# A change to a kernel

A Trainium2 kernel in raw Bass. Each change is traced through the code before it is run; then its result is given, and at the end why.

## The inputs

From the reference program:

~~~python
D_MODEL = 1024
BATCH = 1
SEQ = 256
DEPTH = 2
CHUNK = 64
N_A_LAYERS = DEPTH // 2
N_B_LAYERS = DEPTH - N_A_LAYERS
EPS = 1e-6
MA_HEADS = 8
MA_QK = 64
MA_V = D_MODEL // MA_HEADS
MA_CONV = 4
MA_QK_COLS = 2 * MA_HEADS * MA_QK
MA_PROJ = MA_QK_COLS + 2 * D_MODEL + 2 * MA_HEADS
SB_HEADS = 16
SB_DIM = D_MODEL // SB_HEADS
SB_BLOCK = 128
PEER_HEADS = 8
PEER_NKEYS = 128
PEER_EXPERTS = PEER_NKEYS * PEER_NKEYS
PEER_QDIM = 256
PEER_TOPK = 16
PEER_BLOCK = 128
PLE_DIM = 256
N_MIXERS = 2
D_FF = 2816
FFN_HALF = 0.5
MLA_HEADS = 16
MLA_Q_RANK = 512
MLA_KV_RANK = 256
MLA_NOPE = 64
MLA_ROPE = 32
MLA_V = 64
ROPE_THETA = 10000.0
FOX_HEADS = 16
FOX_HEAD_DIM = 64
Q_BLOCK = 128
N_MLA_LAYERS = (DEPTH + N_MIXERS - 1) // N_MIXERS
N_FOX_LAYERS = DEPTH // N_MIXERS
_drawn_inputs = setup_inputs
def setup_inputs(seed=0):
    out = dict(first_inputs(seed))
    for name, value in second_inputs(seed + 1).items():
        if name != "x":
            out[name + "_2"] = value
    return out
def setup_inputs(seed=0):
    import zlib
    import numpy as np
    out = dict(_drawn_inputs(seed))
    spreads = {}
    factors = {'ada_b': 3.315,
     'norm_mix_g': 6.409,
     'norm_ffn_g': 4.495,
     'ma_hnorm_g': 7.991,
     'kv_ada_b': 8.0,
     'kv_norm_g': 8.0,
     'k_norm_g': 8.0,
     'sb_q_norm_g': 8.0,
     'mla_g_q_lat_2': 3.612,
     'mla_g_qn_2': 3.76,
     'mla_g_kn_2': 3.477,
     'fox_g_qn_2': 3.949,
     'fox_g_kn_2': 3.056,
     'g_ple_2': 5.648}
    for name, (base, spread) in spreads.items():
        noise = np.random.default_rng([zlib.crc32(name.encode()), seed]).standard_normal(out[name].shape)
        drawn = base * np.exp(spread * noise) if base else spread * noise
        out[name] = __import__('jax').numpy.asarray(drawn.astype(out[name].dtype))
    for name, factor in factors.items():
        out[name] = (out[name] * factor).astype(out[name].dtype)
    return out
~~~

## The kernel

This version passes the check below. Parts that the changes do not touch are left out, as marked.

~~~python
import math
from contextlib import ExitStack
import numpy as np
import concourse.bass as bass
from concourse import mybir
F32 = mybir.dt.float32
F32R = mybir.dt.float32r
I32 = mybir.dt.int32
U32 = mybir.dt.uint32
ALU = mybir.AluOpType
ACT = mybir.ActivationFunctionType
AX = mybir.AxisListType
P = 128
S = 256
NT = S // P
D = 1024
KD = D // P
TW = 512
EPS = 1e-6
HUGE = 3.0e38
MH, MQK, MV = 8, 64, 128
SH, SD = 16, 64
PH, PK, PTOP = 8, 128, 16
PSLOTS = PH * PTOP
# ... lines 25 to 31 left out
RING = 6
UNIT = 2 * TW
PAIRS = 3
AHEAD = 1
ROWS = 12
def build(nc, d):
    ctx = ExitStack()
    with ctx:
        def sb(name, shape, dt=F32):
            return ctx.enter_context(nc.sbuf_tensor("sb_" + name, shape, dt))
        def sem(name):
            return ctx.enter_context(nc.semaphore(name))
        X = sb("x", [P, NT, D])
# ... lines 45 to 47 left out
        XTF = nc.alloc_sbuf_tensor_at("sb_xT_whole", [P, 2 * KD * S], F32, offset=xt_at)
        MOD = sb("mod", [P, 6 * D])
        GAIN = sb("gain", [P, 2, D])
        w_at = nc.sbuf_base
        W = sb("w", [P, RING, UNIT])
        WL = nc.alloc_sbuf_tensor_at("sb_w_lo", [P, RING, UNIT], F32R, offset=w_at)
# ... lines 54 to 61 stand in the diff
        ident = sb("ident", [P, P])
        ones = sb("ones", [P, P])
        after = sb("after", [P, P])
        before = sb("before", [P, P])
# ... lines 66 to 70 left out
        ccol = sb("ccol", [P, KD])
# ... lines 72 to 81 left out
        ARENA = 18432
        arena_at = nc.sbuf_base
        A = sb("arena", [P, ARENA])
        AR = nc.alloc_sbuf_tensor_at("sb_arena_r", [P, ARENA], F32R, offset=arena_at)
        PS = ctx.enter_context(nc.psum_tensor("ps", [P, 8, TW], F32))
        def part(start, *shape, of=None):
            n = int(np.prod(shape))
            assert start + n <= ARENA, (start, shape)
            v = (A if of is None else of)[:, start:start + n]
            if len(shape) == 2:
                v = v.rearrange("p (a b) -> p a b", b=shape[1])
            elif len(shape) == 3:
                v = v.rearrange("p (a b c) -> p a b c", b=shape[1], c=shape[2])
# ... lines 95 to 121 stand in the diff
            return lambda t, j: ("copy", dst[:, t, j * width:(j + 1) * width])
# ... lines 123 to 125 left out
        def peer(layer):
            model_norm(f"norm_ffn_g{layer}", mod(3), mod(4))
# ... lines 128 to 144 stand in the diff
        m_h = part(8208, NT, D)
        stage("linearT", weights="ma_w_qk", tiles=2, dst=m_qk)
# ... lines 147 to 156 stand in the diff
        s_kv = part(0, NT, 2 * D)
# ... lines 158 to 220 left out
        bias_loaded = sem("bias_loaded")
# ... lines 222 to 224 left out
        w_loaded = [sem(f"w_loaded{q}") for q in range(RING)]
        unit_used = sem("unit_used")
        hi_ready = sem("hi_ready")
        lo_ready = sem("lo_ready")
        names = ["bank_ready", "bank_free0", "bank_free1", "rms_ready", "h_ready", "sq_ready", "sum_ready", "scaled_ready",
# ... lines 230 to 234 left out
                 "hidden_silu", "hidden_raw", "hidden_hi", "hidden_ready",
# ... lines 236 to 249 stand in the diff
                n = (4 if isinstance(st["dst"], tuple) else 2) * st["tiles"]
                c = dict(bank_ready=3 * st["tiles"], turned_taken0=n, turned_taken1=n)
# ... lines 252 to 267 left out
            elif k == "mlstm":
                c = dict(decay_spread=MH, exponent_ready=MH, exp_ready=MH, scores_ready=MH, probs_ready=MH,
                         pv_ready=MH, pv_taken=MH)
# ... lines 271 to 284 stand in the diff
                         probs_ready=n, pv_ready=n, pv_taken=n)
# ... lines 286 to 291 left out
            elif k == "rope":
                c = dict(angles_ready=1, sines_ready=1)
# ... lines 294 to 300 stand in the diff
        split_before = 0
        for st in STAGES:
            base.append(dict(running))
# ... lines 304 to 318 stand in the diff
                after_["split_before"] = min(AHEAD, after_["units"])
        def at(st, name, n=0):
            return base[st["n"]][name] + n
        def loaded(st, t, kind, n):
            r = (2 * t + kind) * PSLOTS + n
            whole = 2 * NT * PSLOTS * st["gather0"]
            return row_loaded[r % ROWS], 16 * (rows_before(r % ROWS, whole) + r // ROWS + 1)
# ... lines 326 to 331 stand in the diff
        def leave(eng):
            eng.drain().then_inc(stage_done, 1)
        QUERY = (part(0, 16, S, of=AR), part(4096, 16, S, of=AR))
        def picking(tiles, score, cand, hot, rest):
            n, at_ = len(tiles), [0]
            def more(*shape):
                size = n * int(np.prod(shape))
                x = rest[:, at_[0]:at_[0] + size]
                at_[0] += size
                if len(shape) == 1:
                    return x.rearrange("p (t a) -> p t a", t=n)
                if len(shape) == 2:
                    return x.rearrange("p (t a b) -> p t a b", t=n, b=shape[1])
                return x.rearrange("p (t a b c) -> p t a b c", t=n, b=shape[1], c=shape[2])
            return dict(tiles=tiles, score=score, cand=cand, hot=hot,
                        top=more(PH, 2, PTOP), top_at=more(PH, 2, PTOP).bitcast(U32), top_atf=more(PH, 2, PTOP),
                        best=more(PH, PTOP), best_at=more(PH * PTOP).bitcast(U32),
                        row=more(PH * PTOP).bitcast(U32), col=more(PH * PTOP).bitcast(U32),
                        rowf=more(PH * PTOP), colf=more(PH * PTOP),
                        exp_row=more(PH * PTOP), exp_col=more(PH * PTOP), sums=more(PH))
        def four(x, b, c):
            return x.rearrange("p (t b c) -> p t b c", b=b, c=c)
# ... lines 354 to 365 stand in the diff
        WIDE = part(12288, 32, 4, 32)
# ... lines 367 to 416 left out
        def used(pos, turn=0):
            return RING + pos + 1 + turn * RING
        def split_hi(act, st, q, turn=0):
# ... lines 420 to 422 left out
        def upper_part(act, st, q, turn=0):
# ... lines 424 to 426 left out
        def split_lo(dve, st, q, turn=0):
# ... lines 428 to 430 left out
        def lower_part(eng, e, st, q, turn=0):
# ... lines 432 to 437 left out
        def _(sp):
            sp.dma_start(X[:, :, :], d["x"]).then_inc(inputs_loaded, 16)
            def load(st, n, pos, turn):
                sp.wait_ge(unit_used, turn * RING + pos + 1)
                src = d[st["weights"]][n] if isinstance(n, int) else \
                    d[st["weights"]][bass.ds(n, 1)].rearrange("a p n -> (a p) n")
                sp.dma_start(W[:, pos % RING, 0:st["floats"]], src).then_inc(w_loaded[pos % RING], 16)
            for st in STAGES:
                units, pos = st["units"], st["unit0"]
                turns = units // RING if units >= 2 * RING else 0
                if turns:
                    with sp.Fori(0, turns) as i:
                        for q in range(RING):
# ... lines 451 to 456 stand in the diff
        @block.gpsimd
        def _(pool):
# ... lines 459 to 483 left out
# ... lines 484 to 490 stand in the diff
                    pool.wait_ge(SEM[name], count)
                    pool.sem_inc(SEM["claimed"], 1)
                def fetch(t, kind, n):
# ... lines 494 to 498 left out
                    pool.indirect_dma_start(
                        ROW[:, r % ROWS, :], None, v_dram if kind else u_dram,
                        bass.IndirectOffsetOnAxis(ap=(LISTED if kind else EXPERT)[:, t, n:n + 1], axis=0)
# ... lines 502 to 508 stand in the diff
                    for n in range(PSLOTS):
                        fetch(t, 1, n)
            def headnorm(st):
                k, hd, heads = st["gain"], st["hd"], st["heads"]
                pool.wait_ge(gain_loaded[k % 2], 16 * (k // 2 + 1))
                pool.wait_ge(SEM["scaled_ready"], at(st, "scaled_ready", 1))
# ... lines 515 to 538 stand in the diff
# ... lines 539 to 555 left out
        def _(pe):
# ... lines 557 to 560 left out
            def keep_warm(products, bank=7):
                for _ in range(products):
                    mm(PS[:, bank, :], warm[:, 0:P], warm[:, :], start=True, stop=True)
# ... lines 564 to 567 left out
            def moving(st, q, turn, lhs, kc, width, halves, free):
                per = kc // 2
                for u in range(per):
                    w = [x[:, 0:2 * width].rearrange("p (k n) -> p k n", n=width)
                         for x in unit_of(st, q * per + u, turn)]
                    for t in range(halves):
                        if u == 0 and free is not None:
                            pe.wait_ge(SEM[f"bank_free{t}"], at(st, f"bank_free{t}", q - PAIRS + 1) + free)
# ... lines 576 to 579 left out
                        if t == halves - 1:
                            ins.then_inc(unit_used, 1)
                        elif u == per - 1:
                            ins.then_inc(SEM["bank_ready"], 1)
            def linear(st):
# ... lines 585 to 619 stand in the diff
                        w = [x.rearrange("p (k n) -> p k n", n=TW) for x in unit_of(st, j * KD // 2 + u)]
# ... lines 621 to 636 left out
            def gates(st):
                groups = st["groups"]
                for g in range(groups):
                    w = [x.rearrange("p (k n) -> p k n", n=P) for x in unit_of(st, g)]
                    for k in range(KD):
                        for n, (a, c) in enumerate(PASSES):
                            ins = mm(PS[:, g, 0:S], w[c][:, k, :], XT[a][:, k, :], start=k + n == 0,
# ... lines 644 to 649 stand in the diff
                        ins = tr(PS[:, 3, t * MH:(t + 1) * MH], g_floor[0:MH, t * P:(t + 1) * P], ident[0:MH, 0:MH])
                    ins.then_inc(SEM["rowsT_ready"], 1)
            def transposes(st, jobs):
                n = 0
                for src, chunks, width, _ in jobs:
                    for t in range(NT):
                        if st["kind"] == "norm":
                            pe.wait_ge(SEM["h_ready"], at(st, "h_ready", t + 1))
                        for c0 in range(0, chunks, 4):
# ... lines 659 to 663 left out
# ... lines 664 to 669 stand in the diff
                    pe.wait_ge(fetched, 16 * st["fetched"])
# ... lines 671 to 677 stand in the diff
                q_of = lambda h: m_conv[(h % 2) * MQK:(h % 2 + 1) * MQK, h // 2, :]
                k_of = lambda h: m_conv[(h % 2) * MQK:(h % 2 + 1) * MQK, MH // 2 + h // 2, :]
# ... lines 680 to 689 left out
# ... lines 690 to 696 stand in the diff
# ... lines 697 to 701 left out
            def subkeys(st):
                keep_warm(8)
                w = [x[:, 0:2 * PK].rearrange("p (k n) -> p k n", n=PK) for x in unit_of(st, 0)]
                for t in range(NT):
                    for b in range(16):
# ... lines 707 to 709 left out
                        if b % 4 == 3:
# ... lines 711 to 717 stand in the diff
# ... lines 718 to 812 left out
            def ffn(st):
# ... lines 814 to 823 left out
                def down(q, f, turn, lap):
# ... lines 825 to 832 left out
                    ins.then_inc(unit_used, 1)
# ... lines 834 to 841 left out
# ... lines 842 to 849 stand in the diff
# ... lines 850 to 853 left out
        def _(act):
            f = nc.scalar.activation
            def load_gain(n):
# ... lines 857 to 869 stand in the diff
            def linear(st):
# ... lines 871 to 875 left out
                for j in range(st["tiles"]):
# ... lines 877 to 894 left out
                for j in range(st["tiles"]):
# ... lines 896 to 905 left out
            def log_sigmoid_in(m, pre, a, e):
# ... lines 907 to 910 left out
                f(e[0:m, :], e[0:m, :], ACT.Ln, bias=1.0).then_inc(SEM["log_out"], 1)
            def gates(st):
# ... lines 913 to 915 left out
                act.wait_ge(unit_used, used(st["unit0"] + st["groups"] - 1))
                if st["groups"] == 2:
                    f(g_i[0:MH, :], PS[0:MH, 0, 0:S], ACT.Identity, bias=bias8[0:MH, 0:1])
# ... lines 919 to 924 stand in the diff
# ... lines 925 to 949 left out
            def norm(st):
                if st["gain"] + 1 < len(gains):
                    load_gain(st["gain"] + 1)
                if st["n"] == 1:
                    act.wait_ge(inputs_loaded, 16 * 5)
                w = st["width"]
                for t in range(NT):
                    f(st["dst"](t), st["src"](t), ACT.Square, accum_out=ss[:, t:t + 1])
# ... lines 958 to 963 stand in the diff
# ... lines 964 to 967 left out
                def roots(side):
                    act.wait_ge(SEM["sum_ready"], at(st, "sum_ready", NT * (side + 1)))
                    f(rms[:, side * m:(side + 1) * m], ss[:, side * m:(side + 1) * m], ACT.Sqrt,
                      scale=1.0 / st["hd"], bias=eps[:, 0:1]).then_inc(SEM["rms_ready"], 1)
                for side, (src, _, _) in enumerate(st["sides"]):
                    for t in range(NT):
                        if side:
                            act.wait_ge(SEM["sum_ready"], at(st, "sum_ready", t + 1))
                        f(sq[:, t, 0:n], heads_of(src, t, n), ACT.Square).then_inc(SEM["sq_ready"], 1)
# ... lines 977 to 984 stand in the diff
                load_table(ACT.Exp)
# ... lines 986 to 991 stand in the diff
                    for b in range(0, 4, 2):
# ... lines 993 to 1036 stand in the diff
                    f(GELU[:, t, :], DOTS[:, t, :], ACT.Gelu).then_inc(SEM["gelu_ready"], 1)
            def stick(st):
# ... lines 1039 to 1055 left out
            def softmax(st):
                probs, probT = soft_bufs(st)
                load_table(ACT.Exp)
                for g in range(AH // HG):
# ... lines 1060 to 1068 left out
                    for n in (0, 2):
                        act.wait_ge(SEM["probsT_ready"], at(st, "probsT_ready", 3 * g + n + 1))
                        f(probT[:, n * TW:(n + 1) * TW], PS[:, 3 + n, :], ACT.Copy).then_inc(SEM["probsT_taken0"], 1)
            def ffn(st):
                def hidden(fb, i):
                    b = fb % 2
                    act.wait_ge(unit_used, used(st["unit0"] + (1 if fb == 0 else 3 * fb), i))
                    f(f_gate[:, b, :], PS[:, b, 0:S], ACT.Silu).then_inc(SEM["hidden_silu"], 1)
                    act.wait_ge(SEM["hidden_raw"], at(st, "hidden_raw", fb + 1) + 2 * i)
                    f(f_hidden[0][:, b, :], f_raw[:, b, :], ACT.Copy).then_inc(SEM["hidden_hi"], 1)
                ffn_schedule(act, lambda q, i: split_hi(act, st, q, i), hidden)
# ... lines 1080 to 1091 stand in the diff
                enter(act, st)
# ... lines 1093 to 1103 left out
        def _(dve):
# ... lines 1105 to 1120 stand in the diff
                    split_lo(dve, st, q)
                for j in range(st["tiles"]):
# ... lines 1123 to 1147 left out
                for j in range(st["tiles"]):
# ... lines 1149 to 1291 left out
                def take(h):
                    b = h % 2
                    dve.wait_ge(SEM["pv_ready"], at(st, "pv_ready", h + 1))
                    num = PS[:, 4 + b, :].rearrange("p (t n) -> p t n", t=2)
                    den = m_den.rearrange("p (a b) -> p a b", a=4)
                    cp(den[:, 0, 0:2].unsqueeze(2), num[:, :, MV:MV + 1])
                    dve.drain()
                    stt(den[:, 1, 0:2], den[:, 0, 0:2], -1.0, den[:, 0, 0:2], ALU.mult, ALU.max)
                    dve.drain()
                    tt(den[:, 2, 0:2].unsqueeze(2), den[:, 1, 0:2].unsqueeze(2), m_floor[:, :, h:h + 1], ALU.max)
                    dve.drain()
                    v.reciprocal(den[:, 3, 0:2], den[:, 2, 0:2])
                    dve.drain()
                    for t in range(NT):
                        ts(m_h[:, t, h * MV:(h + 1) * MV], num[:, t, 0:MV], den[:, 3, t:t + 1], None, ALU.mult)
                    dve.drain().then_inc(SEM["pv_taken"], 1)
# ... lines 1308 to 1351 left out
            def best_halves(b):
                every = [(t, h, p) for t in range(len(b["tiles"])) for h in range(PH) for p in range(2)]
                best16([b["score"][:, t, 2 * h + p, :] for t, h, p in every],
                       [b["top"][:, t, h, p, :] for t, h, p in every],
                       [b["top_at"][:, t, h, p, :] for t, h, p in every])
            def best_pairs(b):
                cp(b["top_atf"], b["top_at"])
                for t in range(len(b["tiles"])):
                    tt(b["cand"][:, t, :, :].rearrange("p h (a b) -> p h a b", b=PTOP),
                       b["top"][:, t, :, 0, :].unsqueeze(3).to_broadcast(full),
                       b["top"][:, t, :, 1, :].unsqueeze(2).to_broadcast(full), ALU.add)
                dve.drain()
                both = [(t, h) for t in range(len(b["tiles"])) for h in range(PH)]
                best16([b["cand"][:, t, h, :] for t, h in both], [b["best"][:, t, h, :] for t, h in both],
                       [b["best_at"][:, t, h * PTOP:(h + 1) * PTOP] for t, h in both])
            def chosen(st, b):
                tiles = b["tiles"]
# ... lines 1369 to 1392 left out
                dve.wait_ge(SEM["top_exp"], at(st, "top_exp", 1))
# ... lines 1394 to 1397 left out
# ... lines 1398 to 1407 stand in the diff
# ... lines 1408 to 1428 left out
                for t in range(NT):
# ... lines 1430 to 1436 stand in the diff
                dve.wait_ge(SEM["mixed"], at(st, "mixed", 1))
# ... lines 1438 to 1450 left out
                def take(g):
                    dve.wait_ge(SEM["pv_ready"], at(st, "pv_ready", g + 1))
                    cp(H[:, :, g * 256:(g + 1) * 256], PS[:, 6, :].rearrange("p (t n) -> p t n", t=2)
                       ).then_inc(SEM["pv_taken"], 1)
# ... lines 1455 to 1559 left out
            def ffn(st):
# ... lines 1561 to 1569 left out
                dve.wait_ge(SEM["mixed"], at(st, "mixed", 1))
# ... lines 1571 to 1577 stand in the diff
# ... lines 1578 to 1667 left out
~~~

## The check

Each version is built for the chip and then run in the instruction-level simulator with its race detector on. The run must end, and the outputs must be finite and agree with the reference within bounds. A version can fail by a data race, a semaphore race, a deadlock, NaN or inf, wrong values, a read of memory that it has not written, or a refusal by the build. The simulator fills memory that was never written with NaN and refuses most reads of bytes that still belong to an earlier tile.

## Change 1, to the kernel above

~~~diff
--- before.py
+++ after.py
@@ -54,8 +54,8 @@
         wh_at = nc.sbuf_base
         WH = sb("w_hi", [P, RING, UNIT], F32R)
         WHF = nc.alloc_sbuf_tensor_at("sb_w_hi_whole", [P, RING * UNIT], F32, offset=wh_at)
-        OUTGOING = WHF[:, 0:PAIRS * TW].rearrange("p (a b) -> p a b", b=TW)
-        PARTIAL = WHF[:, PAIRS * TW:(PAIRS + 2) * TW].rearrange("p (a b) -> p a b", b=TW)
+        GATE0 = WHF[:, 5 * UNIT:6 * UNIT]
+        KVMOD = sb("kvmod", [P, 2 * D])
         warm = sb("warm", [P, TW], F32R)
         groups_sum = sb("groups_sum", [P, P])
         own_column = sb("own_column", [P, 32, 32])
@@ -95,27 +95,33 @@
             elif len(shape) == 4:
                 v = v.rearrange("p (a b c e) -> p a b c e", b=shape[1], c=shape[2], e=shape[3])
             return v
-        GATE0 = XTF[:, 0:D]
-        KVMOD = XTF[:, KD * S:KD * S + 2 * D]
+        BIAS = part(13952, TW)
+        PARTIAL = part(14464, 2, TW)
+        CHUNKS = 28
+        def modulation(c):
+            if c < 24:
+                at_ = c % 12 * TW
+                return MOD[:, at_:at_ + TW], c % 12 in (2, 3, 8, 9)
+            return KVMOD[:, (c - 24) * TW:(c - 23) * TW], c >= 26
         STAGES = []
         def stage(kind, **kw):
             kw["kind"] = kind
             kw["n"] = len(STAGES)
             STAGES.append(kw)
         gains = []
-        def norm(src, width, gain, shift=None, scale=None, dst=None):
+        def norm(src, width, gain, shift=None, scale=None, dst=None, ada=()):
             gains.append((gain, width))
-            stage("norm", src=src, width=width, gain=len(gains) - 1, shift=shift, scale=scale,
+            stage("norm", ada=ada, src=src, width=width, gain=len(gains) - 1, shift=shift, scale=scale,
                   dst=dst or (lambda t: H[:, t, 0:width]))
         def turn(jobs, decay=False, fetched=0):
             stage("turn", jobs=jobs, decay=decay, fetched=fetched)
         def linear(name, kc, tiles, width, out, fetch=None):
             stage("linear", weights=name, kc=kc, tiles=tiles, width=width, out=out, fetch=fetch)
-        def headnorm(heads, hd, *sides, times=None):
-            stage("headnorm", heads=heads, hd=hd, sides=sides, gain=len(gains), times=times)
+        def headnorm(heads, hd, *sides, times=None, ada=()):
+            stage("headnorm", heads=heads, hd=hd, sides=sides, gain=len(gains), times=times, ada=ada)
             gains.extend((gain, heads * hd if times is not None else hd) for _, gain, _ in sides)
-        def model_norm(gain, shift=None, scale=None):
-            norm(lambda t: X[:, t, :], D, gain, shift, scale)
+        def model_norm(gain, shift=None, scale=None, ada=()):
+            norm(lambda t: X[:, t, :], D, gain, shift, scale, ada=ada)
         def mod(i):
             return MOD[:, i * D:(i + 1) * D]
         def copy_to(dst, width=TW):
@@ -128,17 +134,14 @@
             stage("linearT", weights=f"peer_w_q{layer}", tiles=4,
                   dst=(part(0, 16, S, of=AR), part(4096, 16, S, of=AR)))
             stage("subkeys", layer=layer, weights=f"sub_keys{layer}")
-            if layer == 0:
-                stage("topk", layer=0, weights="ada_w1", bias="ada_b1", tiles=16)
-            else:
-                stage("topk", layer=1)
+            stage("topk", layer=layer, ada=range(16, 24) if layer == 0 else ())
             stage("gather", layer=layer)
             stage("mix_in", gate=GATE0 if layer == 0 else mod(5))
         def ffn(name, gain):
             model_norm(gain)
             stage("ffn", weights=name)
-        stage("ada", weights="ada_w0", bias="ada_b0", tiles=12, dst=MOD, scales=(1, 4))
-        model_norm("norm_mix_g0", mod(0), mod(1))
+        stage("ada", ada=range(0, 4))
+        model_norm("norm_mix_g0", mod(0), mod(1), ada=(4, 5))
         m_qk, m_conv = part(0, 8, S), part(2048, 8, S)
         m_v = part(4096, NT, MH, MV + 1)
         m_o = part(6160, NT, D)
@@ -147,10 +150,10 @@
         stage("linear", weights="ma_w_vo", kc=KD, tiles=4, width=TW,
               out=lambda t, j: ("copy by ACT", m_v[:, t, 4 * j:4 * j + 4, 0:MV]) if j < 2
               else ("sigmoid", m_o[:, t, (j - 2) * TW:(j - 1) * TW]))
-        stage("gates", weights="ma_w_g", groups=2, m=MH)
-        stage("conv")
-        stage("mlstm")
-        headnorm(MH, MV, (m_h, "ma_hnorm_g", 1.0), times=m_o)
+        stage("gates", weights="ma_w_g", groups=2, m=MH, ada=(6, 7, 8))
+        stage("conv", ada=(9, 10, 11))
+        stage("mlstm", ada=(12, 13, 14, 15, 24, 25))
+        headnorm(MH, MV, (m_h, "ma_hnorm_g", 1.0), times=m_o, ada=(26, 27))
         turn([(lambda t, k: m_h[:, t, k * P:(k + 1) * P], KD, P, XT)])
         linear("ma_w_out", KD, 2, TW, residual(mod(2)))
         peer(0)
@@ -236,14 +239,22 @@
                  "angles_ready", "sines_ready", "top_shifted", "top_exp", "picked",
                  "expert_free", "mix_free", "dots_ready", "gelu_ready", "weights_ready", "list_turned", "listed",
                  "weights_turned", "wide_ready",
-                 "parts_ready", "whole_ready", "claimed", "outgoing_free", "mixed"]
+                 "parts_ready", "whole_ready", "whole_taken", "claimed", "mixed"]
         SEM = {n: sem(n) for n in names}
         row_loaded = [sem(f"row_loaded{q}") for q in range(ROWS)]
         def counts(st):
             k = st["kind"]
             c = {}
+            n = len(st.get("ada", ()))
+            if n:
+                c = dict(parts_ready=n, whole_ready=n, whole_taken=n)
+            c.update(own_counts(st))
+            return c
+        def own_counts(st):
+            k = st["kind"]
+            c = {}
             if k == "ada":
-                c = dict(bank_free0=st["tiles"], parts_ready=st["tiles"], whole_ready=st["tiles"])
+                return c
             elif k == "linear":
                 c = dict(bank_ready=st["tiles"], bank_free0=st["tiles"], bank_free1=st["tiles"])
             elif k == "linearT":
@@ -271,14 +282,12 @@
             elif k == "subkeys":
                 c = dict(bank_ready=7)
             elif k == "topk":
-                c = dict(top_shifted=1, top_exp=1, picked=2 if "tiles" in st else 1, bank_free0=st.get("tiles", 0), parts_ready=st.get("tiles", 0),
-                         whole_ready=st.get("tiles", 0), outgoing_free=st.get("tiles", 0))
+                c = dict(top_shifted=1, top_exp=1, picked=1)
             elif k == "gather":
                 n = NT * PSLOTS
                 c = dict(expert_free=n, mix_free=n, dots_ready=NT, gelu_ready=NT, weights_ready=NT, list_turned=NT,
                          listed=NT, weights_turned=NT, wide_ready=4 * NT, mixed=1)
-                if st["layer"] == 1:
-                    c.update(top_shifted=1, top_exp=1, picked=1)
+                c.update(top_shifted=1, top_exp=1, picked=1)
             elif k == "stick":
                 n = SH // HG
                 c = dict(scores_ready=n, scores_taken=n, soft_ready=n, log_in=n, between_ready=n, exponent_ready=n, exp_ready=n,
@@ -294,7 +303,7 @@
             return c
         base = []
         running = {n: 0 for n in names}
-        running.update(sines_ready=1, outgoing_free=PAIRS)
+        running.update(sines_ready=1)
         units_before = 0
         gathers_before = 0
         norms_before = 0
@@ -304,15 +313,16 @@
             for n_, v_ in counts(st).items():
                 running[n_] += v_
             st["unit0"] = units_before
-            st["units"] = {"ada": st.get("tiles", 0) * KD // 2, "topk": st.get("tiles", 0) * KD // 2, "linear": st.get("tiles", 0) * st.get("kc", 0) // 2,
+            st["units"] = {"linear": st.get("tiles", 0) * st.get("kc", 0) // 2,
                            "linearT": st.get("tiles", 0) * KD // 2, "gates": st.get("groups", 0), "subkeys": 1,
                            "ffn": 3 * FB}.get(st["kind"], 0)
             st["floats"] = {"linear": 2 * st.get("width", 0), "subkeys": 2 * PK}.get(st["kind"], UNIT)
-            units_before += st["units"]
+            st["ada0"] = units_before + st["units"]
+            units_before += st["units"] + len(st.get("ada", ())) * KD // 2
             st["gather0"] = gathers_before
             gathers_before += st["kind"] == "gather"
             st["split0"] = split_before
-            split_before += 0 if st["kind"] in ("topk", "ada") else st["units"]
+            split_before += st["units"]
         for st, after_ in zip(STAGES, STAGES[1:] + [{}]):
             st["next"] = after_ if st["kind"] in ("norm", "turn") and after_.get("units") else None
             if st["next"]:
@@ -326,6 +336,8 @@
         def rows_before(slot, whole):
             per = 2 * NT * PSLOTS
             return whole // per * (per // ROWS + (slot < per % ROWS))
+        def spare_banks(st):
+            return [(6, 7)] if st["kind"] == "mlstm" else [(4, 5), (6, 7)]
         def enter(eng, st):
             if st["n"]:
                 eng.wait_ge(stage_done, 4 * st["n"])
@@ -354,12 +366,11 @@
         SCORE = part(8192, NT, 16, PK)
         CAND = part(0, NT, PH, PTOP * PTOP)
         HOT = part(4096, PH, PTOP, PTOP)
-        PICK_BOTH = picking((0, 1), SCORE, CAND, HOT, A[:, 12288:16384])
-        PICK_FIRST = picking((0,), SCORE[:, 0:1], CAND[:, 0:1], HOT, A[:, 12288:16384])
+        PICK_FIRST = picking((0,), SCORE[:, 0:1], CAND[:, 0:1], HOT, A[:, 10240:12288])
         PICK_LATE = picking((1,), four(XTF[:, 0:2048], 16, PK), four(XTF[:, 2048:4096], PH, PTOP * PTOP),
                             WHF[:, 0:2048].rearrange("p (h a b) -> p h a b", a=PTOP, b=PTOP), WHF[:, 2048:4096])
         def score_of(st, t):
-            return PICK_LATE["score"][:, 0] if st["layer"] == 1 and t == 1 else SCORE[:, t]
+            return PICK_LATE["score"][:, 0] if t == 1 else SCORE[:, t]
         GATE = part(18176, NT, PSLOTS)
         EXPERT = part(17920, NT, PSLOTS).bitcast(I32)
         ROW = part(0, ROWS, D)
@@ -451,6 +462,13 @@
                             load(st, i * RING + q, pos + q, i)
                 for q in range(turns * RING, units):
                     load(st, q, pos + q, 0)
+                for n, c in enumerate(st.get("ada", ())):
+                    for u in range(KD // 2):
+                        pos = st["ada0"] + 4 * n + u
+                        sp.wait_ge(unit_used, pos + 1)
+                        sp.dma_start(W[:, pos % RING, :],
+                                     d["ada_w0"][4 * c + u] if c < 12 else d["ada_w1"][4 * (c - 12) + u]
+                                     ).then_inc(w_loaded[pos % RING], 16)
             sp.wait_ge(stage_done, 4 * len(STAGES))
             sp.dma_start(d["out"], X[:, :, :]).then_inc(stored, 16)
             sp.wait_ge(stored, 16)
@@ -484,7 +502,6 @@
             pool.affine_select(out=causal[:, :], in_=causal[:, :], compare_op=ALU.is_ge, fill=-HUGE,
                                base=P, pattern=[[-1, S]], channel_multiplier=1)
             pool.drain().then_inc(consts_ready, 1)
-            pool.drain().then_inc(SEM["outgoing_free"], PAIRS)
             def gather(st):
                 u_dram, v_dram = d[f"peer_u{st['layer']}"], d[f"peer_v{st['layer']}"]
                 def claim(name, count):
@@ -502,7 +519,7 @@
                     ).then_inc(row_loaded[r % ROWS], 16)
                 for t in range(NT):
                     if t == 1:
-                        claim("picked", at(st, "picked", 1) if st["layer"] else at(st, "picked"))
+                        claim("picked", at(st, "picked", 1))
                     for n in range(PSLOTS):
                         fetch(t, 0, n)
                     claim("listed", at(st, "listed", t + 1))
@@ -515,24 +532,10 @@
                 for t in range(NT):
                     x = heads_of(st["sides"][0][0], t, heads * hd).rearrange("p (h e) -> p h e", e=hd)
                     pool.tensor_tensor(x, x, GAIN[:, k % 2, 0:hd].unsqueeze(1).to_broadcast([P, heads, hd]), ALU.mult)
-            def topk(st):
-                def take(j, lap, dst):
-                    pool.wait_ge(SEM["bank_free0"], at(st, "bank_free0", j + 1) + lap)
-                    pool.tensor_tensor(dst, dst, OUTGOING[:, j % PAIRS, :], ALU.add
-                                       ).then_inc(SEM["outgoing_free"], 1)
-                own = 6 * D // TW
-                pool.wait_ge(bias_loaded, 16 * 4)
-                with pool.Fori(0, own // PAIRS) as i:
-                    for j in range(PAIRS):
-                        take(j, i * PAIRS, MOD[:, bass.ds(i * (PAIRS * TW) + j * TW, TW)])
-                for j in range(own, st["tiles"]):
-                    take(j, 0, KVMOD[:, (j - own) * TW:(j - own + 1) * TW])
             for st in STAGES:
                 enter(pool, st)
                 if st["kind"] == "gather":
                     gather(st)
-                elif st["kind"] == "topk" and "tiles" in st:
-                    topk(st)
                 elif st["kind"] == "headnorm" and len(st["sides"]) == 2:
                     headnorm(st)
                 elif st.get("decay") and st["kind"] == "turn":
@@ -585,35 +588,41 @@
                 for j in range(st["tiles"]):
                     moving(st, j, 0, lambda a, k, t: XT[a][:, k, t * P:(t + 1) * P], st["kc"], st["width"], NT,
                            0 if j >= PAIRS else None)
-            def vector_times(st, tiles):
-                def parts(j):
-                    for u in range(KD // 2):
-                        pos = st["unit0"] + 4 * j + u
-                        pe.wait_ge(w_loaded[pos % RING], (pos // RING + 1) * 16)
-                        w = W[:, pos % RING, :].rearrange("p (k n) -> p k n", n=TW)
-                        for k in range(2):
-                            kk = 2 * u + k
-                            g = kk % 4
-                            ins = mm(PS[32 * g:32 * g + 32, 2 * (j % PAIRS), :],
-                                     ccol[:, kk:kk + 1].to_broadcast([P, 32]), w[:, k, :], start=kk < 4, stop=kk >= 4)
-                        ins.then_inc(unit_used, 1)
-                def whole(j):
-                    if j >= PAIRS:
-                        pe.wait_ge(SEM["bank_free0"], at(st, "bank_free0", j - PAIRS + 1))
-                    pe.wait_ge(SEM["parts_ready"], at(st, "parts_ready", j + 1))
-                    mm(PS[:, 2 * (j % PAIRS) + 1, :], groups_sum[:, :], PARTIAL[:, j % 2, :], start=True, stop=True
-                       ).then_inc(SEM["whole_ready"], 1)
-                parts(0)
-                for j in range(1, tiles):
-                    parts(j)
-                    whole(j - 1)
-                whole(tiles - 1)
+            def products(st, n):
+                pairs = spare_banks(st)
+                bank, c = pairs[n % len(pairs)][0], st["ada"][n]
+                if n >= len(pairs):
+                    pe.wait_ge(SEM["parts_ready"], at(st, "parts_ready", n - len(pairs) + 1))
+                mm(PS[0:32, bank, :], ident[0:CHUNKS, c:c + 1].to_broadcast([CHUNKS, 32]), BIAS[0:CHUNKS, :],
+                   start=True, stop=False)
+                for u in range(KD // 2):
+                    pos = st["ada0"] + 4 * n + u
+                    pe.wait_ge(w_loaded[pos % RING], (pos // RING + 1) * 16)
+                    w = W[:, pos % RING, :].rearrange("p (k n) -> p k n", n=TW)
+                    for k in range(2):
+                        kk = 2 * u + k
+                        g = kk % 4
+                        ins = mm(PS[32 * g:32 * g + 32, bank, :], ccol[:, kk:kk + 1].to_broadcast([P, 32]), w[:, k, :],
+                                 start=kk in (1, 2, 3), stop=kk >= 4)
+                    ins.then_inc(unit_used, 1)
+            def whole(st, n):
+                pairs = spare_banks(st)
+                if n >= len(pairs):
+                    pe.wait_ge(SEM["whole_taken"], at(st, "whole_taken", n - len(pairs) + 1))
+                pe.wait_ge(SEM["parts_ready"], at(st, "parts_ready", n + 1))
+                mm(PS[:, pairs[n % len(pairs)][1], :], groups_sum[:, :], PARTIAL[:, n % 2, :], start=True, stop=True
+                   ).then_inc(SEM["whole_ready"], 1)
+            def modulations(st):
+                for n in range(len(st["ada"])):
+                    products(st, n)
+                    if n:
+                        whole(st, n - 1)
+                if st["ada"]:
+                    whole(st, len(st["ada"]) - 1)
             def ada(st):
                 pe.wait_ge(SEM["sines_ready"], 1)
-                vector_times(st, st["tiles"])
-            def topk(st):
-                if "tiles" in st:
-                    vector_times(st, st["tiles"])
+                pe.wait_ge(bias_loaded, 16 * 4)
+                modulations(st)
             def linearT(st):
                 for j in range(st["tiles"]):
                     for u in range(KD // 2):
@@ -644,6 +653,7 @@
                                      stop=k == KD - 1 and n == 2)
                     ins.then_inc(unit_used, 1)
                 if groups == 2:
+                    modulations(st)
                     pe.wait_ge(SEM["scan_ready"], at(st, "scan_ready", 1))
                     for t in range(NT):
                         tr(PS[:, 2, t * MH:(t + 1) * MH], g_r[0:MH, t * P:(t + 1) * P], ident[0:MH, 0:MH])
@@ -664,6 +674,9 @@
                             ins.then_inc(SEM["turned"], 1)
                             n += 1
             def headnorm(st):
+                if st["ada"]:
+                    modulations(st)
+                    return
                 keep_warm(st["heads"] * st["hd"] * (30 if len(st["sides"]) == 1 else 58) // D)
             def turn(st):
                 if st["fetched"]:
@@ -671,7 +684,10 @@
                 transposes(st, st["jobs"])
             def norm(st):
                 dst = st["dst"]
-                keep_warm(12)
+                if st["ada"]:
+                    modulations(st)
+                else:
+                    keep_warm(12)
                 transposes(st, [(lambda t, c: dst(t)[:, c * P:(c + 1) * P], st["width"] // P, P, XT)])
                 keep_warm(4)
             def mlstm(st):
@@ -690,7 +706,12 @@
                 for h in range(MH):
                     if h + 1 < MH:
                         scores(h + 1)
-                    keep_warm(6)
+                    if 0 < h <= len(st["ada"]):
+                        whole(st, h - 1)
+                    if h < len(st["ada"]):
+                        products(st, h)
+                    else:
+                        keep_warm(6)
                     b = h % 2
                     pe.wait_ge(SEM["probs_ready"], at(st, "probs_ready", h + 1))
                     if h >= 2:
@@ -711,7 +732,7 @@
                             ins.then_inc(unit_used if t * 4 + b // 4 == 7 else SEM["bank_ready"], 1)
             def gather(st):
                 for t in range(NT):
-                    pe.wait_ge(SEM["picked"], at(st, "picked", t * st["layer"]))
+                    pe.wait_ge(SEM["picked"], at(st, "picked", t))
                     tr(PS[:, 4 + t, 0:P], EXPERTF[:, t, :], ident[:, :]).then_inc(SEM["list_turned"], 1)
                     pe.wait_ge(SEM["weights_ready"], at(st, "weights_ready", t + 1))
                     tr(PS[:, 6 + t, 0:P], WEIGHTS[:, t, :], ident[:, :]).then_inc(SEM["weights_turned"], 1)
@@ -842,8 +863,8 @@
                 for b in range(4):
                     ins = mm(PS[:, 4 + b, :], zrow[:, 0:P], zrow[:, :], start=False, stop=True, skip_group_check=True)
                 ins.then_inc(SEM["mixed"], 1)
-            parts = dict(ada=ada, topk=topk, norm=norm, headnorm=headnorm, linear=linear, linearT=linearT,
-                         gates=gates, mlstm=mlstm, turn=turn, subkeys=subkeys, gather=gather, stick=stick,
+            parts = dict(ada=ada, topk=modulations, conv=modulations, norm=norm, headnorm=headnorm, linear=linear,
+                         linearT=linearT, gates=gates, mlstm=mlstm, turn=turn, subkeys=subkeys, gather=gather, stick=stick,
                          softmax=softmax, ffn=ffn)
             for st in STAGES:
                 enter(pe, st)
@@ -857,13 +878,15 @@
                 name, width = gains[n]
                 act.dma_start(GAIN[:, n % 2, 0:width], d[name].partition_broadcast(P)).then_inc(gain_loaded[n % 2], 16)
             act.dma_start(ccol[:, :], d["c"]).then_inc(bias_loaded, 16)
+            for rows, name in ((slice(0, 12), "ada_b0"), (slice(12, 24), "ada_b1"), (slice(24, 28), "kv_ada_b")):
+                act.dma_start(BIAS[rows, :], d[name].rearrange("(c n) -> c n", n=TW)).then_inc(bias_loaded, 16)
             act.dma_start(bias8[0:MH, :], d["ma_b_if"]).then_inc(inputs_loaded, 16)
             act.dma_start(bias16[:, :], d["fox_b_f"]).then_inc(inputs_loaded, 16)
             act.dma_start(m_cw, d["conv_w"]).then_inc(inputs_loaded, 16)
             act.dma_start(posi[:, :], d["positions"]).then_inc(inputs_loaded, 16)
             act.dma_start(r_freq, d["rope_freq"].partition_broadcast(P)).then_inc(rope_loaded, 16)
             load_gain(0)
-            act.wait_ge(bias_loaded, 16)
+            act.wait_ge(bias_loaded, 16 * 4)
             f(ccol[:, :], ccol[:, :], ACT.Silu).then_inc(SEM["sines_ready"], 1)
             def load_table(func):
                 f(unread[:, :], eps[:, :], func)
@@ -919,6 +942,7 @@
                     f(g_f[0:MH, :], PS[0:MH, 1, 0:S], ACT.Identity, bias=bias8[0:MH, 1:2])
                     act.drain().then_inc(SEM["gates_in"], 1)
                     log_sigmoid_in(MH, g_f, g_t, g_e)
+                    modulations(st)
                     act.wait_ge(SEM["rowsT_ready"], at(st, "rowsT_ready", 1))
                     f(m_floor, PS[:, 3, 0:NT * MH].rearrange("p (a b) -> p a b", b=MH), ACT.Exp
                       ).then_inc(SEM["floor_ready"], 1)
@@ -958,6 +982,7 @@
                     act.drain()
                     f(rms[:, t:t + 1], ss[:, t:t + 1], ACT.Sqrt, scale=1.0 / w, bias=eps[:, 0:1]
                       ).then_inc(SEM["rms_ready"], 1)
+                modulations(st)
                 split_ahead(st)
                 taken(st, [(None, w // P, P, XT)])
             def headnorm(st):
@@ -977,8 +1002,13 @@
                         if side and t == 0:
                             roots(0)
                 roots(len(st["sides"]) - 1)
+                modulations(st)
             def conv(st):
                 for b in range(8):
+                    if b % 2 == 0 and b // 2 < len(st["ada"]):
+                        part_of(st, b // 2)
+                    if b % 2 == 0 and 0 < b // 2 <= len(st["ada"]):
+                        modulated(st, b // 2 - 1)
                     act.wait_ge(SEM["conv_ready"], at(st, "conv_ready", b + 1))
                     f(m_conv[:, b, :], m_conv[:, b, :], ACT.Silu)
             def mlstm(st):
@@ -986,6 +1016,10 @@
                 for h in range(MH):
                     act.wait_ge(SEM["exponent_ready"], at(st, "exponent_ready", h + 1))
                     f(m_w[:, h % 2, :], m_w[:, h % 2, :], ACT.Exp).then_inc(SEM["exp_ready"], 1)
+                    if h < len(st["ada"]):
+                        part_of(st, h)
+                    if 0 < h <= len(st["ada"]):
+                        modulated(st, h - 1)
             def subkeys(st):
                 split_hi(act, st, 0)
                 for t in range(NT):
@@ -993,44 +1027,39 @@
                         n = t * 4 + b
                         act.wait_ge(SEM["bank_ready"], at(st, "bank_ready", n + 1))
                         f(score_of(st, t)[:, 4 * b:4 * b + 4, :], PS[:, n, :].rearrange("p (a b) -> p a b", b=P), ACT.Copy)
-            def part_of(st, j):
-                act.wait_ge(unit_used, used(st["unit0"] + 4 * j + 3))
-                if j >= 2:
-                    act.wait_ge(SEM["whole_ready"], at(st, "whole_ready", j - 1))
-                f(PARTIAL[:, j % 2, :], PS[:, 2 * (j % PAIRS), :], ACT.Copy).then_inc(SEM["parts_ready"], 1)
+            def part_of(st, n):
+                act.wait_ge(unit_used, used(st["ada0"] + 4 * n + 3))
+                if n >= 2:
+                    act.wait_ge(SEM["whole_ready"], at(st, "whole_ready", n - 1))
+                pairs = spare_banks(st)
+                f(PARTIAL[:, n % 2, :], PS[:, pairs[n % len(pairs)][0], :], ACT.Copy).then_inc(SEM["parts_ready"], 1)
+            def modulated(st, n):
+                pairs = spare_banks(st)
+                dst, is_scale = modulation(st["ada"][n])
+                act.wait_ge(SEM["whole_ready"], at(st, "whole_ready", n + 1))
+                f(dst, PS[:, pairs[n % len(pairs)][1], :], ACT.Copy, bias=1.0 if is_scale else 0.0
+                  ).then_inc(SEM["whole_taken"], 1)
+            def modulations(st, first=0, end=None):
+                end = len(st["ada"]) if end is None else end
+                for n in range(first, end):
+                    part_of(st, n)
+                    if n > first:
+                        modulated(st, n - 1)
+                if end > first:
+                    modulated(st, end - 1)
             def topk(st):
-                if "tiles" in st:
+                if st["ada"]:
                     f(GATE0, mod(5), ACT.Copy)
                     act.drain()
-                    act.dma_start(MOD[:, :], d[st["bias"]].partition_broadcast(P)).then_inc(bias_loaded, 16)
-                    act.dma_start(KVMOD, d["kv_ada_b"].partition_broadcast(P)).then_inc(bias_loaded, 16)
-                def one_plus(x, tiles):
-                    act.wait_ge(SEM["outgoing_free"], at(st, "outgoing_free", tiles))
-                    f(x, x, ACT.Copy, bias=1.0)
-                def take(j):
-                    act.wait_ge(SEM["whole_ready"], at(st, "whole_ready", j + 1))
-                    act.wait_ge(SEM["outgoing_free"], at(st, "outgoing_free", j + 1 - PAIRS))
-                    f(OUTGOING[:, j % PAIRS, :], PS[:, 2 * (j % PAIRS) + 1, :], ACT.Copy
-                      ).then_inc(SEM["bank_free0"], 1)
-                def columns_(first, end):
-                    for j in range(first, end):
-                        part_of(st, j)
-                        if j > first:
-                            take(j - 1)
-                    take(end - 1)
-                if "tiles" in st:
-                    columns_(0, 9)
-                    one_plus(mod(1), 4)
+                    modulations(st, 0, 4)
                 act.wait_ge(SEM["top_shifted"], at(st, "top_shifted", 1))
-                best = (PICK_BOTH if st["layer"] == 0 else PICK_FIRST)["best"]
+                best = PICK_FIRST["best"]
                 f(best, best, ACT.Exp).then_inc(SEM["top_exp"], 1)
-                if "tiles" in st:
-                    columns_(9, st["tiles"])
-                    one_plus(mod(4), 10)
-                    one_plus(KVMOD[:, D:2 * D], 16)
+                if st["ada"]:
+                    modulations(st, 4)
             def gather(st):
                 for t in range(NT):
-                    if t == 1 and st["layer"] == 1:
+                    if t == 1:
                         act.wait_ge(SEM["top_shifted"], at(st, "top_shifted", 1))
                         f(PICK_LATE["best"], PICK_LATE["best"], ACT.Exp).then_inc(SEM["top_exp"], 1)
                     act.wait_ge(SEM["dots_ready"], at(st, "dots_ready", t + 1))
@@ -1080,12 +1109,7 @@
             def rope(st):
                 act.wait_ge(SEM["angles_ready"], at(st, "angles_ready", 1))
                 f(r_cs, r_ang, ACT.Sin).then_inc(SEM["sines_ready"], 1)
-            def ada(st):
-                act.dma_start(st["dst"][:, 0:st["tiles"] * TW], d[st["bias"]].partition_broadcast(P)
-                              ).then_inc(bias_loaded, 16)
-                for j in range(st["tiles"]):
-                    part_of(st, j)
-            parts = dict(ada=ada, norm=norm, linear=linear, linearT=linearT, gates=gates, conv=conv, mlstm=mlstm,
+            parts = dict(ada=modulations, norm=norm, linear=linear, linearT=linearT, gates=gates, conv=conv, mlstm=mlstm,
                          headnorm=headnorm, turn=turn, subkeys=subkeys, topk=topk,
                          gather=gather, stick=stick, softmax=softmax, ffn=ffn, rope=rope)
             for st in STAGES:
@@ -1105,16 +1129,6 @@
             v = nc.vector
             tt, ts, stt, cp = v.tensor_tensor, v.tensor_scalar, v.scalar_tensor_tensor, v.tensor_copy
             dve.wait_ge(consts_ready, 1)
-            def ada(st):
-                tiles, dst = st["tiles"], st["dst"]
-                dve.wait_ge(bias_loaded, 16 * 2)
-                for j in range(tiles):
-                    o = dst[:, j * TW:(j + 1) * TW]
-                    dve.wait_ge(SEM["whole_ready"], at(st, "whole_ready", j + 1))
-                    tt(o, o, PS[:, 2 * (j % PAIRS) + 1, :], ALU.add).then_inc(SEM["bank_free0"], 1)
-                dve.drain()
-                for s in st["scales"]:
-                    ts(dst[:, s * D:(s + 1) * D], dst[:, s * D:(s + 1) * D], 1.0, None, ALU.add)
             def linear(st):
                 per = st["kc"] // 2
                 for q in range(per):
@@ -1398,10 +1412,9 @@
                 tt(GATE[:, mine].rearrange("p t (h k) -> p t h k", k=PTOP), b["best"], sums, ALU.mult)
                 dve.drain().then_inc(SEM["picked"], len(tiles))
             def topk(st):
-                b = PICK_BOTH if st["layer"] == 0 else PICK_FIRST
-                best_halves(b)
-                best_pairs(b)
-                chosen(st, b)
+                best_halves(PICK_FIRST)
+                best_pairs(PICK_FIRST)
+                chosen(st, PICK_FIRST)
             def gather(st):
                 def listing(t):
                     dve.wait_ge(SEM["list_turned"], at(st, "list_turned", t + 1))
@@ -1430,7 +1443,7 @@
                     listing(t)
                     dots(t)
                     spread(t)
-                    if t == 0 and st["layer"] == 1:
+                    if t == 0:
                         best_halves(PICK_LATE)
                         best_pairs(PICK_LATE)
                         chosen(st, PICK_LATE)
@@ -1571,7 +1584,7 @@
                 for t in range(NT):
                     stt(X[:, t, :], PS[:, 4 + 2 * t:6 + 2 * t, :].rearrange("p a b -> p (a b)"), 0.5, X[:, t, :],
                         ALU.mult, ALU.add)
-            parts = dict(ada=ada, norm=norm, linear=linear, linearT=linearT, gates=gates, conv=conv, mlstm=mlstm,
+            parts = dict(norm=norm, linear=linear, linearT=linearT, gates=gates, conv=conv, mlstm=mlstm,
                          headnorm=headnorm, turn=lambda st: taken(st, st["jobs"]), subkeys=subkeys, topk=topk,
                          gather=gather, mix_in=mix_in, stick=stick, softmax=softmax, mla_keys=mla_keys, rope=rope,
                          ffn=ffn)
~~~

### Trace

1. The hunks in order.
- GATE0 moves to WHF 5120:6144. KVMOD becomes its own 8 KiB tensor. OUTGOING goes.
- BIAS sits at arena 13952:14464 and PARTIAL at 14464:15488. `modulation(c)` maps 28 chunks.
- Stages take `ada=` lists: 0-3 ada, 4-5 norm, 6-8 gates, 9-11 conv, 12-15 with 24-25 mlstm, 26-27 headnorm, 16-23 topk.
- `whole_taken` replaces `outgoing_free`. Counts, `ada0`, `split0` and `spare_banks` change.
- PICK_FIRST scratch moves to 10240:12288, and the late pick is used for both layers.
- SP loads the ada units. Pool's topk goes.
- PE gets `products`, `whole` and `modulations`. ACT gets `part_of`, `modulated`, `modulations` and three bias DMAs. DVE's ada goes.

2. Chunk map. c=0..3 fill mod(0) and mod(1), which the first norm needs; 2 and 3 add 1.0. c=4,5 fill mod(2) before `ma_w_out`. c=6..9 fill mod(3) and mod(4), and 8,9 add 1.0. c=10,11 fill mod(5). c=12..15 overwrite mod(0) and mod(1) after their only layer 0 use. c=16..23 overwrite mod(2)..mod(5) in topk, after `f(GATE0, mod(5), ACT.Copy)` and a drain. c=26,27 are the KV scale. The old scales (1, 4, KV upper half) match.

3. Weight units. For c=27 the source is `d["ada_w1"][4 * 15 + 3]`, index 63 of the old 16 tiles times 4. `ada0 = unit0 + units`, and the running total adds 4 per chunk. SP loads in that order, and PE adds one `unit_used` per unit. The ada stage has units 0, so `st["weights"]` is never read there. These counts agree.

4. Bias rows. Three DMAs fill BIAS rows 0:12, 12:24 and 24:28. With ccol that makes four increments of 16, and PE and ACT wait for `16 * 4`, the full total. The Trainium skill says only the full count means landed data, which holds here. `ident[0:28, c:c+1]` broadcast to 32 columns picks row c of BIAS.

5. Accumulation. The bias product opens quadrant 0 with start=True. kk=0 has start False and adds. kk=1,2,3 open quadrants 1-3, and kk=4..7 add. The Trainium skill's PSUM page makes `first_mm` clearing local to bank × quadrant, so the bias survives. It enters once, through quadrant 0, before `groups_sum`.

6. Pick buffers. With one tile the scratch is 3*256 + 8*128 + 8 = 1800 floats, under 2048. `SCORE[:, 0]` ends at 10240, so there is no overlap. Tile 1's score goes to XTF 0:2048 and its candidates to XTF 2048:4096, which KVMOD has left. PICK_LATE's WHF 0:4096 misses GATE0 at 5120. `picked` counts one in topk and one in gather, matching PE's `at(st, "picked", t)` and Pool's `at(st, "picked", 1)`.

7. BIAS and PARTIAL must survive until topk ends. WIDE covers 12288:16384 but belongs to gather. The mLSTM scratch addresses are on left-out lines, so an overlap there is unsettled. The growth by KVMOD also depends on a total that cannot be formed.

8. mlstm, possible deadlock. Does PE's `whole(h-1)` at trip h block on ACT? It needs part h-1, which ACT copies in its trip h-1 after `exp`. ACT's part needs products(h-1), issued in PE's trip h-1. `whole(1)` at trip 2 needs `whole_taken` 1, given by ACT's trip 1. No cycle appears on these lines.

9. mlstm, bank use. `spare_banks` gives `[(6, 7)]`, so products use bank 6 and every whole uses bank 7. Six chunks are listed.
- Trip 0: products(0), no warm products.
- Trip 1: whole(0) into bank 7, then products(1).
- Trip 5: whole(4), products(5).
- Trip 6: `if 0 < h <= len(st["ada"])` gives whole(5) into bank 7 and one `whole_ready`. Then `h < 6` is false, so `keep_warm(6)` runs.

10. Which bank does that use? `def keep_warm(products, bank=7)` does `mm(PS[:, bank, :], warm[:, 0:P], warm[:, :], start=True, stop=True)`, and the call gives no bank. So six full-bank writes to bank 7 follow whole(5) directly.

11. Who reads bank 7 then? ACT in trip 6 runs `modulated(st, 5)`: it waits for `whole_ready` at 6 and reads `PS[:, 7, :]` into KVMOD chunk 25. Its `whole_taken` increment signals that the read is over. PE waits on `whole_taken` only inside `whole`, and no whole(6) exists. The `probs_ready` wait comes after `keep_warm`, so it orders nothing here. `scores(7)` was issued before whole(5), so its waits cannot cover the read either. Nothing orders ACT's read with PE's overwrite.

12. On timing, ACT can read only after whole(5) completes, when PE is already streaming the warm products. The Trainium skill's PSUM page names a TensorE write beside a ScalarE read of one bank × quadrant as a collision. The values would be spoiled too, since chunk 25 could hold the warm product.

13. The first norm has a similar shape: whole(1) goes to bank 7, then transposes, then `keep_warm(4)` in bank 7. ACT reads bank 7 in `modulated(1)`. The `h_ready` waits rest on `rms_ready`, which ACT gives before its modulations. The transposes' own waits are left out, so this one is probable, not settled. Headnorm returns after its modulations and avoids the clash; gates and topk print no warm products beside theirs.

14. Weighing. The chunk map, unit counts, accumulation flags and pick scratch hold. The mlstm trip 6 conflict on bank 7 is unordered on every schedule, with the norm's possibly earlier. The race detector should report it before outputs are compared, so a data race on a PSUM bank is the expected failure.

Verdict before the run: it fails with a data race (chance of passing: 5 in 100).

### Result

The version failed with a data race.

~~~text
PsumBankConflict: PSUM bank conflict (core 0): Activation READ(ps) and the earlier PE WRITE(ps) both use PSUM bank 7, partitions 0-31, and nothing orders them: the earlier instruction is PE instruction #80 and engine Activation is only synchronized with PE instructions through #60.
Prior Instruction I-6532 :  PE Matmult out=[dt.float32@ps_set+3584:[[4096, 128], [1, 512]]] in=[dt.float32r@sb_warm_set:[[512, 128], [1, 512]], dt.float32r@sb_warm_set:[[512, 128], [1, 128]]] start_tensor_calc=True stop_tensor_calc=True tile_size=(128, 128) tile_position=(0, 0) 
Current Instruction I-14495 : ACT Activation wait:S[whole_ready]>=6 out=[dt.float32@sb_mod_set+2560:[[6144, 128], [1, 512]]] in=[dt.float32@ps_set+3584:[[4096, 128], [1, 512]], 0, 1, 0] func=ActivationFunctionType.Copy  update:S[whole_taken]++1
~~~

## Trying a fix

Step 13's norm clash: `whole_ready` 6 and offset 2560 mark chunk 5; Activation is ordered through PE #60, likely whole(1), before warm product #80. Steps 9-11 give mlstm's twin. PE must wait for `whole_taken` before rewriting bank 7; waiting before norm's transposes also covers their unprinted banks.

~~~diff
--- before.py
+++ after.py
@@ -687,4 +687,5 @@
                 if st["ada"]:
                     modulations(st)
+                    pe.wait_ge(SEM["whole_taken"], at(st, "whole_taken", len(st["ada"])))
                 else:
                     keep_warm(12)
@@ -712,4 +713,5 @@
                         products(st, h)
                     else:
+                        pe.wait_ge(SEM["whole_taken"], at(st, "whole_taken", len(st["ada"])))
                         keep_warm(6)
                     b = h % 2
~~~

Both waits count every `whole_taken` of their stage, so ACT's last bank 7 read precedes the warm products. No cycle appears: ACT gives norm's increments before it takes transposes, and in mlstm trip 6 it needs only the exponent that PE's following `probs_ready` wait needs anyway. No space or count changes. The main risk is a second fault hidden so far, chiefly mLSTM or conv scratch on left-out lines overlapping BIAS or PARTIAL. Chance of passing: 77 in 100.

The patched version passed the check.

The pass confirms both waits on this build and in the simulator, with no deadlock; the patched version was not run on a chip, and neither hunk was tested alone. The norm's wait cures the fault but stands before the transposes, not just before `keep_warm(4)`, so their overlap with ACT's reads is given up for banks on left-out lines. A wait is not the only cure: `keep_warm` takes a `bank`. In mlstm bank 6 would serve on the printed lines, because `whole(5)` has already waited for `parts_ready`, which ACT gives with its last read of that bank. In the norm the same holds only if the transposes, whose banks are on left-out lines, do not use bank 6. The norm's move was not run.

## Why change 1 failed

Before the change the same `keep_warm(4)` was harmless: ada used banks 0 to 5 and had finished before the norm, and no printed line of the norm read bank 7. The deciding rule is in the message and the Trainium skill's PSUM page: TensorE writing while ScalarE reads one bank × quadrant collides. A chip is exposed too, to error 1004 or a chunk spoiled by warm products (not run).

The trace in hindsight. The forecast was right, but it was ranked on mLSTM; the reported pair is that of step 13, held there as "probable, not settled" because the transposes' waits are left out. The result settles that doubt. Step 11's `whole_ready` "at 6" counts within the stage: the absolute value is 4 + 2 + 3 + 3 + 6 = 18, so the message's 6 is not that wait. The mLSTM conflict of steps 9 to 12 follows from the printed code, but the run stopped before it, and the patched version orders both places. Its pass also settles step 7's doubts on overlap with mLSTM scratch and on space, as far as the simulator and build show.

To carry over. When work is moved into stages that already run filler matmuls, check the filler's default bank against the last result the new work leaves there, and find what orders that result's final read before the filler; if nothing does, add a wait or give the filler a bank whose reads are already ordered before it.
